# A change to a kernel

A Trainium2 kernel in raw Bass for eight cores. Each change is traced through the code before it is run; then its result is given, and at the end why.

## The inputs

From the reference program:

~~~python
D_MODEL = 1024
BATCH = 16
SEQ = 2048
DEPTH = 1
MOBA_HEADS = 8
MOBA_HEAD_DIM = 64
MOBA_BLOCK = 256
MOBA_TOPK = 3
MOBA_Q_CHUNK = 16
MOBA_WIDTH = MOBA_HEADS * MOBA_HEAD_DIM
DIFF_HEADS = 4
DIFF_HEAD_DIM = 64
DIFF_Q_BLOCK = 128
DIFF_WIDTH = DIFF_HEADS * 2 * DIFF_HEAD_DIM
N_BRANCHES = 2
IN_COLS = 3 * MOBA_WIDTH + 3 * DIFF_WIDTH + N_BRANCHES * D_MODEL
D_FF = -(-8 * D_MODEL // (3 * 256)) * 256
NORM_EPS = 1e-6
SUBLN_EPS = 1e-5
ALIBI_MAX_BIAS = 8.0
NEG = -1e30
def setup_inputs(seed: int = 0) -> dict:
    key = jax.random.key(seed)
    ks = jax.random.split(key, 17)
    L, D = DEPTH, D_MODEL
    def normal(k, shape, scale):
        return jax.random.normal(k, shape, dtype=jnp.float32) * scale
    def gain(k, n):
        return 1.0 + normal(k, (L, n), 0.05)
    return {
        'x': normal(ks[0], (BATCH, SEQ, D), 1.0),
        'norm_mix_pre_g': gain(ks[1], D),
        'w_in': normal(ks[2], (L, D, IN_COLS), D ** -0.5),
        'w_branch_a': normal(ks[3], (L, MOBA_WIDTH, D), MOBA_WIDTH ** -0.5),
        'w_branch_b': normal(ks[4], (L, DIFF_WIDTH, D), DIFF_WIDTH ** -0.5),
        'lam_q1': normal(ks[5], (L, DIFF_HEAD_DIM), 0.1),
        'lam_k1': normal(ks[6], (L, DIFF_HEAD_DIM), 0.1),
        'lam_q2': normal(ks[7], (L, DIFF_HEAD_DIM), 0.1),
        'lam_k2': normal(ks[8], (L, DIFF_HEAD_DIM), 0.1),
        'diff_subln_g': gain(ks[9], 2 * DIFF_HEAD_DIM),
        'w_out': normal(ks[10], (L, D, D), D ** -0.5),
        'norm_mix_post_g': gain(ks[11], D),
        'norm_ffn_pre_g': gain(ks[12], D),
        'w_gate': normal(ks[13], (L, D, D_FF), D ** -0.5),
        'w_up': normal(ks[14], (L, D, D_FF), D ** -0.5),
        'w_down': normal(ks[15], (L, D_FF, D), D_FF ** -0.5),
        'norm_ffn_post_g': gain(ks[16], D),
    }
~~~

## The kernel

This version passes the check below. Parts that the changes do not touch are left out, as marked.

~~~python
import numpy as np
import ml_dtypes
import concourse.bass as bass
import concourse.mybir as mybir
from concourse.bass_utils import run_bass_kernel_spmd
F32 = mybir.dt.float32
BF16 = mybir.dt.bfloat16
AF = mybir.ActivationFunctionType
ALU = mybir.AluOpType
AX = mybir.AxisListType
T = 2048
D = 1024
# ... lines 13 to 17 left out
MBANK = ((0, 1, 5, 2), (3, 4, 6, 7))
LOWEST = -3.0e38
class Arena:
# ... lines 21 to 25 left out
    def alloc(self, name, shape, dtype):
        nbytes = 2 if dtype == BF16 else 4
        sz = nbytes
        for s in shape[1:]:
            sz *= s
        off = self.ptr
        self.ptr = (off + sz + 31) // 32 * 32
        assert self.ptr <= self.top, ("SBUF overflow", name, self.ptr, self.top)
        self.n += 1
        return self.nc.alloc_sbuf_tensor_at("%s_%d" % (name, self.n), list(shape), dtype, offset=off)
    def mark(self):
        return self.ptr
    def reset(self, m):
        self.ptr = m
# ... lines 40 to 45 left out
def _host_consts():
# ... lines 47 to 50 left out
    hi = (256 * (pos // 256)).astype(np.float32)
    lo = (pos % 256).astype(np.float32)
# ... lines 53 to 85 left out
        self.g, self.mp, self.c, self.n, self.ch = g, mp, c, n, ch
        self.first, self.last = n == 0, n == c
# ... lines 88 to 91 left out
UNITS = [u for g in range(8) for u in group_units(g)]
NU = len(UNITS)
CHUNK_END = [0] * 128
# ... lines 95 to 103 stand in the diff
    return step[:3] if step[0] in PARTS else step
def opens(step):
    return step[0] in SINGLE or (step[0] in PARTS and step[3] == 0)
def closes(step):
    return step[0] in SINGLE or (step[0] in PARTS and step[3] == PARTS[step[0]] - 1)
def proj(kind, g, c):
    return [(kind, g, c, p) for p in range(PARTS[kind])]
def guard(g, a, qts):
    return [("gr", g, a, qt, pc) for qt in qts for pc in range(qt // 4 + 1)]
def spread(steps, lo, hi):
    return [(lo + (hi - lo) * i / len(steps), st) for i, st in enumerate(steps)]
# ... lines 115 to 119 left out
    for half, lo, hi in ((0, 5, 13), (1, 14, 30)):
        steps = guard(0, 0, range(8 * half, 8 * half + 8))
        for i, st in enumerate(steps):
# ... lines 123 to 127 left out
EARLY = [st for slot in EARLY_SLOTS for st in slot]
class Pass:
    def __init__(self, eng, bank, prev):
        self.eng, self.bank, self.prev, self.number = eng, bank, prev, 0
def columns(n):
# ... lines 133 to 142 stand in the diff
        self.free, self.holder = {5: 0.0, 6: 0.0, 7: 0.0}, {5: None, 6: None, 7: None}
# ... lines 144 to 149 stand in the diff
        self.table[key] = Pass(eng, bank, self.holder[bank])
        self.holder[bank] = key
    def number(self, step):
        n = self.table[pass_key(step)]
        self.count[n.eng] += 1
        n.number = self.count[n.eng]
    def take_early(self):
        bank = 7
        for step in EARLY:
# ... lines 159 to 167 left out
        for half in range(2):
            self.done["rows", 0, 0, half] = 0.0
    def needs(self, step):
        kind = step[0]
        if kind == "qk":
            u = UNITS[step[1]]
            out = [("exp", step[1] - 3)] if step[1] >= 3 else []
            return out + ([("rows", u.g, u.mp, u.c // 4)] if u.n == 0 else [])
# ... lines 176 to 182 stand in the diff
                return []
            out = [("qk" if kind != "v" else "pv", 72 * (g - 1) - 1)] if g >= 2 else []
            return out + [("nt", r) for r in range(4 * c, 4 * c + 4) if self.first] + [("wsl", g)]
        if kind == "ks":
            return [("hs", 7)] if self.first else []
        if kind == "gi":
            return [("ks", step[1]), ("q", step[1], step[3]), ("bias", step[1])]
# ... lines 190 to 218 left out
        self.busy[eng] = max(self.busy[eng], t) + dur
        return self.busy[eng] + self.SEM
    def bias_rows(self, g):
        done = self.done
        if 2 <= g < 8 and ("mt", g - 1, 0, 1) in done and ("qk", 72 * (g - 1) - 1) in done:
            done["bias", g] = max(done["mt", g - 1, 0, 1], done["qk", 72 * (g - 1) - 1]) + 4.5
    def place(self, step):
        self.order.append(step)
        done, kind, t = self.done, step[0], self.start(step)
# ... lines 228 to 254 left out
        elif kind == "hs":
            done[step] = self.after("dve", t, 2.29)
        else:
            if opens(step):
                bank = min(self.free, key=lambda i: self.free[i])
                self.register(step, bank)
                self.free[bank] = 1e9
# ... lines 262 to 268 stand in the diff
                self.number(step)
                dur = {"q": 1.19, "k": 1.19, "v": 0.6, "mt": 0.27, "yt": 0.6, "gr": 0.155 + 0.00105 * width,
                       "ks": 0.3, "nt": 1.03}.get(kind, 0.69)
                end = self.after(n.eng, self.pe + self.TO_PSUM, dur)
# ... lines 273 to 279 stand in the diff
                    done["read", step[1]] = self.pe
    def queues(self):
        done = self.done
        qs = {name: [] for name in ("nx", "nt", "hs", "proj", "gate", "gr", "yt", "qk", "pv")}
        for g in range(8):
            done["wsl", g] = 0.0
        if self.first:
# ... lines 287 to 293 stand in the diff
        for g in range(8):
# ... lines 295 to 312 stand in the diff
            lag = 6.3 if is_diff(g) else 3.3
            qs["yt"] += [(at + 72 + (36 + (b + 1) * (2 * b + 3) if b < 3 else 72) + lag, ("yt", g, b)) for b in range(4)]
# ... lines 315 to 326 stand in the diff
            return late + (50 if self.busy["act"] - self.pe < self.ACT_LEAD else 5)
        if name == "gr":
            return late + (35 if self.busy["dve"] - self.pe < self.DVE_LEAD else 3.2)
        return late + 40 if name == "pv" else late + 30 if name in ("gate", "yt") else 0.88 * late + 10
    def beside(self, qs, i):
# ... lines 332 to 334 left out
        if qs["nx"]:
            r = qs["nx"][0][1][1]
            waiting = qs["nt"] and ("hn", qs["nt"][0][1][1]) in self.done
            if (r < 2 or ("nt", r - 2) in self.table) and not (6 + 2.7 * r > self.pe + 3 and waiting):
# ... lines 339 to 349 left out
    def run(self):
        qs = self.queues()
        i = 0
        while any(qs.values()) or self.later:
# ... lines 354 to 356 left out
            for name, queue in qs.items():
                if name in ("nx", "hs") or not queue:
                    continue
                at, step = queue[0]
# ... lines 361 to 410 left out
    for seq in range(nseq):
        out += [("o", seq, k) for k in range(16)]
        for half in range(2):
# ... lines 414 to 417 left out
def build(nseq=2):
    nc = bass.Bass("TRN2", target_bir_lowering=False)
    def din(name, shape, dt=F32):
        return nc.dram_tensor(name, list(shape), dt, kind="ExternalInput").ap()
# ... lines 422 to 443 left out
    w_in_r4 = w_in.rearrange("(kc p) (a n) -> p kc a n", p=128, n=128)
# ... lines 445 to 450 left out
    ar = Arena(nc, nc.sbuf_base, nc.sbuf_top)
    ps = nc.alloc_psum_tensor("ps", [128, 8, 512], F32)
# ... lines 453 to 463 left out
    TST = [ar.alloc("tst", [128, D], F32) for _ in range(2)]
# ... lines 465 to 478 left out
    REG = [ar.alloc("reg", [128, 8, T], BF16) for _ in range(2)]
# ... lines 480 to 483 left out
    wgu_mark = ar.mark()
    WGU = [ar.alloc("wgu", [128, 8, 512], BF16) for _ in range(2)]
# ... lines 486 to 491 stand in the diff
    ar.reset(work)
    QK.append([ar.alloc("qk", [128, T], BF16) for _ in range(4)])
    VV.append(ar.alloc("vv", [128, 16, 130], BF16))
    PBF = [ar.alloc("pbf", [128, 512], BF16) for _ in range(NPB)]
    WSL.append(ar.alloc("wsl", [128, 8, 384], BF16))
# ... lines 497 to 504 left out
    ind = [ar.alloc("ind", [65, 512], BF16) for _ in range(4)]
# ... lines 506 to 519 left out
    WM = [ar.alloc("wm", [128, 24, 128], BF16) for _ in range(2)]
# ... lines 521 to 530 left out
    SA = [ar.alloc("sa", [128, 512], F32) for _ in range(2)]
    SB_ = [ar.alloc("sb", [128, 512], F32) for _ in range(2)]
    assert ar.mark() <= merge_end
    TA = [TST[0][:, 512 * i:512 * i + 512] for i in range(2)]
    TB = [TST[1][:, 512 * i:512 * i + 512] for i in range(2)]
# ... lines 536 to 541 left out
    sem = nc.alloc_semaphore
# ... lines 543 to 554 left out
    s_rs = sem("row_scales")
# ... lines 556 to 562 stand in the diff
    s_pdve = sem("passes_done_for_dve")
    s_eact = sem("passes_emptied_by_act")
    s_edve = sem("passes_emptied_by_dve")
# ... lines 566 to 569 left out
    s_qk = sem("scores")
    s_exp = sem("probabilities")
    s_pv = sem("weighted_sums")
    s_rl = sem("sum_reciprocals")
    s_fin = sem("chunks_normalised")
# ... lines 575 to 579 left out
    s_yt = sem("last_y_transposed")
    s_ytc = sem("last_y_copied")
    s_wm = [sem("merge_weights_%d" % i) for i in range(2)]
    s_wo = sem("w_out_loaded")
    s_mm = sem("merge_gate_products")
    s_mb = sem("merge_branch_products")
    s_sg = sem("merge_gates")
    s_mt = sem("merged_steps")
# ... lines 588 to 612 left out
    def rows_loaded(e, what, seq, k):
        rows, sem_, value = rows_landed(what, seq, k)
# ... lines 615 to 617 left out
        what, seq, k = LOADS[i]
# ... lines 619 to 630 left out
        half, r = divmod(n - 16, 52)
# ... lines 632 to 634 left out
    def emptied(e, seq, key):
        e.wait_ge(*emptying(seq, key))
    def emptying(seq, key):
        n = PLAN[seq].table[key]
        return (s_eact if n.eng == "act" else s_edve), BASE[seq][n.eng] + n.number
    def made(e, seq, key):
        e.wait_ge(*making(seq, key))
    def making(seq, key):
        n = PLAN[seq].table[key]
        return (s_pact if n.eng == "act" else s_pdve), BASE[seq][n.eng] + n.number
    def down_read(e, seq, t):
# ... lines 646 to 651 stand in the diff
        def norm_transposes(seq, k, bank):
# ... lines 653 to 660 left out
        def y_transposes(seq, g, b, bank):
            psb = ps[:, bank, :].bitcast(BF16)
            for t in range(4):
                ins = e.transpose(out=psb[:, t * 128:(t + 1) * 128], in_=YG[g % 2][:, 4 * b + t, :], identity=ident[:])
                if t == 0 and is_diff(g):
                    ins._wait_ge(s_dy, 32 * seq + 8 * (g // 2) + 2 * b + 2)
                elif t == 0:
                    ins._wait_ge(s_fin, 128 * seq + 16 * g + 8 + 2 * b + 2)
            return ins
# ... lines 670 to 680 left out
        def scores(seq, what):
# ... lines 682 to 689 left out
            for j, (col, q0, nq) in enumerate(u.parts):
# ... lines 691 to 693 left out
                if us >= 3 and j == 0:
                    ins._wait_ge(s_exp, us - 2)
                if u.last:
                    ins = e.matmul(ps[:, sb, col:col + 128], lhsT=ident[:], rhs=negtri[:], start=False, stop=True)
            ins.then_inc(s_qk, 1)
        def weighted_sum(seq, what):
            u = UNITS[what]
            us = seq * NU + what
            chs = 128 * seq + u.ch
            pb = PBF[us % NPB]
            acc = accumulators(u.ch)
            v0, w = (0, 129) if is_diff(u.g) else ((0, 65), (65, 65))[u.mp]
# ... lines 706 to 714 stand in the diff
                e.wait_ge(s_fin, chs - 1)
            begun = not u.first
            for j, (col, q0, nq) in enumerate(u.parts):
                for t in range(q0 // 128, 2):
                    pc = col + t * 128 - q0
                    ins = e.matmul(acc[:, t, 0:w], lhsT=pb[:, pc:pc + 128],
                                   rhs=VV[u.g % 2][:, 2 * u.n + j, v0:v0 + w], start=not begun,
                                   stop=u.last and j == t, skip_group_check=True)
                    if j == 0 and t == 0:
                        ins._wait_ge(s_exp, us + 1)
                    begun = True
            ins.then_inc(s_pv, 1)
        def attention_pass(seq, step):
            kind, g = step[0], step[1]
            hT = REG[seq % 2]
# ... lines 730 to 732 left out
            free = None
            if opens(step) and n.prev:
                free = emptying(seq, n.prev)
# ... lines 736 to 739 left out
            if kind in ("q", "k"):
                _, _, c, part = step
                if part == 0:
                    if g == 0 and seq == 0:
# ... lines 744 to 759 stand in the diff
                    ins = e.matmul(ps[:, bank, i * 128:(i + 1) * 128], lhsT=hT[:, kc, tt * 128:(tt + 1) * 128],
                                   rhs=w[:, kc, 256:384], start=(kc == 0), stop=(kc == 7))
# ... lines 762 to 768 stand in the diff
                        ins = e.matmul(ps[:, bank, 0:8], lhsT=w[:, kc, 128:256], rhs=hsx[:, h, kc, :],
                                       start=(kc == 0 and h == 0), stop=(kc == 7 and h == 1))
                        if kc == 0 and h == 0 and free:
                            ins._wait_ge(*free)
# ... lines 773 to 779 stand in the diff
                if a == 0 and c == 2:
                    e.wait_ge(s_qkx[p], 64 * (4 * seq + g // 2 + 1))
                if a == 0:
                    emptied(e, seq, ("q", g, c))
                ins = e.matmul(ps[0:72, bank, :], lhsT=diffw[a][:, :], rhs=QK[p][a][0:72, c * 512:(c + 1) * 512],
                               start=True, stop=True)
                if free:
                    ins._wait_ge(*free)
            elif kind == "gm":
                _, _, a, c = step
                if free:
                    e.wait_ge(*free)
                for hh in range(2):
                    cs = slice(hh * 256, (hh + 1) * 256)
                    ins = e.matmul(ps[0:72, bank, cs], lhsT=pairsum[:, 2 * c + hh, :], rhs=ind[2 * a + c - 2][:, cs],
                                   start=True, stop=True)
                    if hh == 0:
                        ins._wait_ge(*emptying(seq, ("gi", g, a, c)))
            elif kind == "gr":
# ... lines 799 to 813 left out
                if free:
                    ins._wait_ge(*free)
# ... lines 816 to 818 left out
            elif kind == "yt":
                if free:
                    e.wait_ge(*free)
                ins = y_transposes(seq, g, step[2], bank)
            elif kind == "nt":
                if free:
                    e.wait_ge(*free)
                ins = norm_transposes(seq, step[1], bank)
            else:
                _, _, a, hf = step
# ... lines 829 to 835 stand in the diff
            if closes(step):
                ins.then_inc(s_pact if n.eng == "act" else s_pdve, 1)
        e.wait_ge(s_ident, 16)
        for seq in range(nseq):
            hT, yT = REG[seq % 2], REG[1 - seq % 2]
            for step in PLAN[seq].order:
                if step[0] == "qk":
                    scores(seq, step[1])
                elif step[0] == "pv":
# ... lines 845 to 883 stand in the diff
            h2T = hT
            for k in range(16):
                for hf in range(2):
                    for kc in range(8):
# ... lines 888 to 891 left out
                        elif hf == 0 and kc == 0:
                            ins._wait_ge(s_mt, 96 * seq + (93 if k == 0 else 96))
# ... lines 894 to 897 left out
            for entry in FFN[seq]:
# ... lines 899 to 909 left out
                elif kind == "gu":
# ... lines 911 to 919 left out
                    cs = slice(half * 1024 + c2 * 512, half * 1024 + (c2 + 1) * 512)
# ... lines 921 to 948 left out
        ins = e.activation(out=junk[:], in_=src, func=AF.Square, accum_out=ss[:, 0:1])
        ins._wait_ge(s_source, value)
        ins.then_inc(s_done, 1)
        ins = e.activation(out=ss[:, 1:2], in_=ss[:, 0:1], func=AF.Ln, scale=1.0 / D, bias=epsD[:, 0:1])
        ins._wait_ge(s_done, 3 * k + 1)
        ins.then_inc(s_done, 1)
        ins = e.activation(out=ss[:, 1:2], in_=ss[:, 1:2], func=AF.Exp, scale=-0.5)
        ins._wait_ge(s_done, 3 * k + 2)
        ins.then_inc(s_done, 1)
    def program_act(e):
        e.wait_ge(s_cset, 3)
        def norm_scale(seq, k):
# ... lines 961 to 963 left out
            rows, s_rows, landed = rows_landed("n", seq, k)
# ... lines 965 to 981 left out
        def empty_pass(seq, step):
# ... lines 983 to 987 left out
            cs = slice(a * 512, (a + 1) * 512)
# ... lines 989 to 991 left out
            full = making(seq, pass_key(step))
            if kind == "q":
                e.activation(out=q[0][0:64, cs], in_=ps[0:64, bank, :], func=AF.Copy, scale=0.125)._wait_ge(*full)
                ins = e.activation(out=q[1][0:64, cs], in_=ps[64:128, bank, :], func=AF.Copy, scale=0.125)
            elif kind == "k":
                e.activation(out=q[2][0:64, cs], in_=ps[0:64, bank, :], func=AF.Copy)._wait_ge(*full)
                ins = e.activation(out=q[3][0:64, cs], in_=ps[64:128, bank, :], func=AF.Copy)
            elif kind == "v":
                ins = e.activation(out=VV[g % 2][:, 4 * a:4 * a + 4, 1:129],
                                   in_=ps[:, bank, :].rearrange("p (t d) -> p t d", t=4), func=AF.Copy)
                ins._wait_ge(*full)
            elif kind == "yt":
                ins = y_copy(seq, g, a, bank)
                ins._wait_ge(*full)
            else:
                ins = e.activation(out=mrow[a][step[3]], in_=ps[0:16, bank, :].bitcast(BF16)[:, 0:128], func=AF.Copy)
                ins._wait_ge(*full)
            ins.then_inc(s_eact, 1)
        for seq in range(nseq):
            for step in PLAN[seq].order:
# ... lines 1012 to 1017 left out
                elif kind == "qk":
                    us = seq * NU + step[1]
                    w = UNITS[step[1]].width
                    if us >= NPB:
                        e.wait_ge(s_pv, us - NPB + 1)
                    ins = e.activation(out=PBF[us % NPB][:, 0:w], in_=ps[:, us % 3, 0:w], func=AF.Exp)
                    ins._wait_ge(s_qk, us + 1)
                    ins.then_inc(s_exp, 1)
                elif kind == "fb":
                    ch = step[1]
# ... lines 1028 to 1031 left out
                    for t in range(2):
                        ins = e.activation(out=dSQ[:, t, :], in_=dY[:, 2 * c + t, :], func=AF.Square,
                                           accum_out=dSS[f % 2][:, t:t + 1])
                        if t == 0:
                            ins._wait_ge(s_fin, 128 * seq + ch + 1)
                        ins.then_inc(s_dq, 1)
                    ins = e.activation(out=dRS[f % 4][:], in_=dSS[f % 2][:], func=AF.Ln, scale=1.0 / 128,
                                       bias=epsS[:, 0:1])
                    ins._wait_ge(s_dq, 2 * f + 2)
                    ins.then_inc(s_drs, 1)
                    ins = e.activation(out=dRS[f % 4][:], in_=dRS[f % 4][:], func=AF.Exp, scale=-0.5, bias=ln08[:, 0:1])
                    ins._wait_ge(s_drs, 2 * f + 1)
# ... lines 1044 to 1061 stand in the diff
                row_scale(e, ps[:, pair(k):pair(k) + 2, :].rearrange("p b n -> p (b n)"), 16 * seq + k, SSO, s_ors,
                          s_op, 16 * seq + k + 1)
# ... lines 1064 to 1105 left out
        ins = e.tensor_tensor(out=tst[:], in0=tst[:], in1=resid, op=ALU.add)
        ins._wait_ge(s_done, 3 * k + 2)
        ins.then_inc(s_done, 1)
    def program_dve(e):
# ... lines 1110 to 1112 left out
        def first_constants():
            for sl in range(2):
                e.memset(pmax[sl][:], LOWEST).then_inc(s_vv1, 1)
                e.memset(nmax[sl][:], 0.0).then_inc(s_vv1, 1)
            e.memset(VV[0][:, :, 0:130:129], 1.0).then_inc(s_vv1, 1)
        def second_constants():
# ... lines 1119 to 1126 stand in the diff
                x_k, gain, hn = XFIRST[k], GAF, HNF[k % 2]
            else:
# ... lines 1129 to 1164 left out
        def negated_maxima(seq, step):
# ... lines 1166 to 1169 left out
            ins._wait_ge(*emptying(seq, ("gr", g, a, 8 * b + 7, 2 * b + 1)))
            ins.then_inc(s_nm, 1)
            ins = e.tensor_scalar(out=nmax[a][:, b, 0:8], in0=rm, scalar1=-1.0, scalar2=None, op0=ALU.mult)
            ins._wait_ge(s_nm, 3 * m + 1)
            ins.then_inc(s_nm, 1)
            ins = e.scalar_tensor_tensor(out=nmax[a][:, b, 8:16], in0=rm, scalar=-1.0, in1=nmax[a][:, b, 0:8],
                                         op0=ALU.mult, op1=ALU.subtract)
            ins._wait_ge(s_nm, 3 * m + 2)
# ... lines 1178 to 1184 stand in the diff
            if kind == "nt":
                ins = e.tensor_copy(out=REG[0][:, :, g * 128:(g + 1) * 128],
                                    in_=ps[:, bank, :].bitcast(BF16).rearrange("p (k t) -> p k t", k=8))
                ins._wait_ge(*full)
                ins.then_inc(s_edve, 1)
            elif kind == "gr":
# ... lines 1191 to 1193 left out
                ins._wait_ge(*full)
                ins.then_inc(s_edve, 1)
            elif kind == "ks":
                e.wait_ge(*full)
                e.tensor_copy(out=ksum[0][:], in_=ps[0:64, bank, 0:8])
                e.tensor_copy(out=ksum[1][:], in_=ps[64:128, bank, 0:8]).then_inc(s_edve, 1)
                emptied(e, seq, step)
                for i in range(2):
                    e.tensor_tensor(out=diffw[i][0:64, 0:64].rearrange("p (n m) -> p n m", m=8),
# ... lines 1203 to 1208 stand in the diff
                                      scalar2=None, op0=ALU.is_gt)
                ins._wait_ge(*full)
                ins.then_inc(s_edve, 1)
            else:
# ... lines 1213 to 1216 left out
                ins._wait_ge(*full)
                ins.then_inc(s_edve, 1)
        def finish_chunk(seq, ch):
            g, mp, c = ch // 16, (ch % 16) // 8, ch % 8
            chs = 128 * seq + ch
            acc = accumulators(ch)
# ... lines 1223 to 1227 left out
            ins._wait_ge(s_pv, seq * NU + CHUNK_END[ch])
            ins.then_inc(s_rl, 1)
            if not is_diff(g):
# ... lines 1231 to 1234 left out
                ins.then_inc(s_fin, 1)
            elif mp == 0:
# ... lines 1237 to 1241 left out
                ins.then_inc(s_fin, 1)
            else:
# ... lines 1244 to 1249 left out
                e.wait_ge(s_fin, chs - 7)
                ins = e.scalar_tensor_tensor(out=dY[:, 2 * c, :], in0=acc[:, 0, 1:129],
                                             scalar=rlam[c % 2][:, 0:1], in1=dY[:, 2 * c, :],
                                             op0=ALU.mult, op1=ALU.add)
                ins._wait_ge(s_dl, f + 1)
                e.scalar_tensor_tensor(out=dY[:, 2 * c + 1, :], in0=acc[:, 1, 1:129],
                                       scalar=rlam[c % 2][:, 1:2], in1=dY[:, 2 * c + 1, :],
                                       op0=ALU.mult, op1=ALU.add).then_inc(s_fin, 1)
# ... lines 1258 to 1264 stand in the diff
                    norm_rows(0, step[1])
                elif kind == "hs":
                    block_sum(0, step[1])
                elif kind == "lam":
                    e.wait_ge(s_lamt, 16)
                    lamtv = lamt[:].rearrange("p (a b d) -> p a b d", a=2, b=2)
                    e.tensor_tensor(out=lamp[:].rearrange("p (a d) -> p a d", a=2), in0=lamtv[:, :, 0, :],
                                    in1=lamtv[:, :, 1, :], op=ALU.mult).then_inc(s_lam, 1)
# ... lines 1273 to 1287 left out
            for step in range(32):
                j, c = divmod(step, 4)
# ... lines 1290 to 1300 stand in the diff
            e.wait_ge(s_mt, 96 * (seq + 1))
# ... lines 1302 to 1311 left out
            for entry in FFN[seq]:
# ... lines 1313 to 1317 left out
                elif kind == "nt" and seq + 1 < nseq and what % 2 == 1:
                    block_sum(seq + 1, what // 2)
                elif kind == "es":
                    e.wait_ge(s_gu, 176 * (seq + 1))
# ... lines 1322 to 1328 stand in the diff
                    empty_pass(seq + 1, what)
                elif kind == "gu":
                    half = (used - 16) // 52
                    f, c2 = divmod(what, 2)
# ... lines 1333 to 1352 left out
            if seq + 1 < nseq:
# ... lines 1354 to 1369 stand in the diff
            e.dma_start(out=wm[:, 4:8, :], in_=w_b_r[:, :, js:js + 128]).then_inc(s_wm[j % 2], 16)
            e.dma_start(out=wm[:, 8:16, :], in_=w_in_r[:, :, 3072 + js:3072 + js + 128]).then_inc(s_wm[j % 2], 16)
            e.dma_start(out=wm[:, 16:24, :], in_=w_in_r[:, :, 4096 + js:4096 + js + 128]).then_inc(s_wm[j % 2], 16)
        def gate_up_weights(fp):
            w = WGU[fp % 2]
            e.dma_start(out=w[:, :, 0:256], in_=w_gate_r[:, :, 256 * fp:256 * fp + 256]).then_inc(s_wgu[fp % 2], 16)
            e.dma_start(out=w[:, :, 256:512], in_=w_up_r[:, :, 256 * fp:256 * fp + 256]).then_inc(s_wgu[fp % 2], 16)
        def diff_outputs(seq, g):
            if g >= 2:
                made(e, seq, ("yt", g - 2, 3))
            for c in range(8):
                f = 32 * seq + 8 * (g // 2) + c
                ins = e.tensor_tensor(out=dYG[c % 2][:], in0=dY[:, 2 * c:2 * c + 2, :],
                                      in1=gsub[:].unsqueeze(1).to_broadcast([128, 2, 128]), op=ALU.mult)
                ins._wait_ge(s_fin, 128 * seq + 16 * g + 8 + c + 1)
                ins.then_inc(s_dg, 1)
                e.wait_ge(s_dg, f + 1)
                ins = e.tensor_tensor(out=YG[g % 2][:, 2 * c:2 * c + 2, :], in0=dYG[c % 2][:],
# ... lines 1388 to 1398 stand in the diff
            next_weights(seq, 3)
# ... lines 1400 to 1406 left out
                e.dma_start(out=woT[:, 4 * hf:4 * hf + 4, :], in_=w_out_r[:, 4 * hf:4 * hf + 4, :]).then_inc(s_wo, 16)
# ... lines 1408 to 1419 stand in the diff
                for fp in range(NFP):
                    if fp >= 2 or half == 1:
                        e.wait_ge(s_gu, 2 * (base + max(0, 4 * (fp - 1))))
                        gate_up_weights(fp)
                    if half == 0:
                        e.dma_start(out=Wd[:, 2 * fp:2 * fp + 2, :],
                                    in_=w_down_r[:, 2 * fp:2 * fp + 2, :]).then_inc(s_wd, 16)
# ... lines 1427 to 1433 stand in the diff
            hA, hB = (8 + g // 2, 8 + g // 2) if is_diff(g) else (g - 1, g)
            q = QK[g % 2]
            if g >= 2:
                e.wait_ge(s_qk, seq * NU + 72 * (g - 1))
            for i, src in enumerate((c_qx[hA], c_qx[hB])):
# ... lines 1439 to 1457 left out
            e.dma_start(out=XIN[i % 3][:], in_=src[seq, k * 128:(k + 1) * 128, :]).then_inc(s_x[i % 3], 16)
# ... lines 1459 to 1469 stand in the diff
            e.wait_ge(s_dn, 16 * seq)
# ... lines 1471 to 1557 left out
~~~

## The check

Each version is built for the chip and then run in the instruction-level simulator with its race detector on. The run must end, and the outputs must be finite and agree with the reference within bounds. A version can fail by a data race, a semaphore race, a deadlock, NaN or inf, wrong values, a read of memory that it has not written, or a refusal by the build. The simulator fills memory that was never written with NaN and refuses most reads of bytes that still belong to an earlier tile.

## Change 1, to the kernel above

~~~diff
--- before.py
+++ after.py
@@ -95,9 +95,18 @@
 for _i, _u in enumerate(UNITS):
     CHUNK_END[_u.ch] = _i + 1
 AHEAD = 2
-PARTS = {"q": 4, "k": 4, "v": 8}
+PARTS = {"q": 4, "k": 4, "v": 8, "ge": 4}
 SINGLE = ("ks", "gi", "gm", "gr", "mt", "yt", "nt")
-EMPTIED_BY_DVE = ("ks", "gi", "gm", "gr", "nt")
+EMPTIED_BY_DVE = ("ks", "gi", "gm", "gr", "nt", "ge")
+EARLY_GATES = 5
+GATE_ORDER = [0, 1, 2, 5, 3, 6, 4] + list(range(7, 32))
+GATE_PLACE = {step: i for i, step in enumerate(GATE_ORDER)}
+def merge_order():
+    out = [("gate", 5), ("branch", 0), ("y", 0), ("gate", 6)] + [("branch", k) for k in range(1, 6)]
+    for k in range(7, 32):
+        out += [("gate", k), ("branch", k - 1)]
+    return out + [("branch", 31)]
+MERGE_ORDER = merge_order()
 def is_pass(step):
     return step[0] in PARTS or step[0] in SINGLE
 def pass_key(step):
@@ -133,10 +142,13 @@
     return 0.0035 + 0.000416 * n
 class Schedule:
     SEM, TO_PSUM = 0.10, 0.27
-    ACT_LEAD, DVE_LEAD, READY = 0.31, 1.14, 0.02
-    PROJ_EARLY, OTHER_EARLY = 11.06, 29.0
+    PLACES = {True: (0.317, 1.56, 0.012, 23.136, 39.177, -0.179, 30.398, 63.033, 36.0, 71.935, 6.738, 31.512, 36.597, 40.001),
+              False: (0.273, 1.341, 0.009, 26.821, 41.385, 3.672, 38.37, 56.447, 42.332, 66.575, 6.894, 22.702, 39.679, 12.361)}
     def __init__(self, first):
         self.first = first
+        (self.ACT_LEAD, self.DVE_LEAD, self.READY, self.PROJ_EARLY, self.OTHER_EARLY, self.QK_FROM, self.QK_TO, self.V_TO,
+         guard_a, guard_b, self.GUARD_HALF, self.GUARD_SPAN, mask_a, mask_b) = self.PLACES[first]
+        self.GUARD_FROM, self.MASK_LAG = (guard_a, guard_b), (mask_a, mask_b)
         self.order, self.table, self.count = [], {}, {"act": 0, "dve": 0}
         self.pe, self.busy = 0.0, {"act": 0.0, "dve": 0.0, "pool": 0.0}
         self.done = {("nm", -1, 0, 0): 0.0}
@@ -144,6 +156,9 @@
         self.later = []
         if not first:
             self.take_early()
+            self.busy["act"], self.busy["dve"], self.free[5] = 2.0, 5.1, 3.5
+            done = self.done
+            done["acc", 0], done["acc", 1] = 0.0, 3.5
     def register(self, step, bank):
         key = pass_key(step)
         eng = "dve" if step[0] in EMPTIED_BY_DVE else "act"
@@ -176,7 +191,11 @@
         if kind == "pv":
             u = UNITS[step[1]]
             out = [("exp", step[1]), ("v", u.g, u.n // 2)]
+            if u.first and u.ch < 2 and not self.first:
+                out.append(("acc", u.ch))
             return out + ([("fin", u.ch - 2)] if u.first and u.ch >= 2 else [])
+        if kind == "ge":
+            return [] if step[3] else [("pv", 503)]
         if kind in PARTS:
             _, g, c, part = step
             if part:
@@ -262,7 +281,7 @@
             n = self.table[pass_key(step)]
             width = min(512, 128 * (step[3] + 1) - 512 * step[4]) if kind == "gr" else 512
             diagonal = columns(128) if kind == "gr" and step[4] == step[3] // 4 else 0
-            self.pe = t + {"q": 2 * columns(512), "k": 2 * columns(512), "v": 4 * columns(128), "ks": 0.5,
+            self.pe = t + {"ge": 2 * columns(512), "q": 2 * columns(512), "k": 2 * columns(512), "v": 4 * columns(128), "ks": 0.5,
                            "gi": columns(512), "gm": 2 * columns(256), "gr": columns(width) + diagonal,
                            "mt": columns(128), "yt": 4 * columns(128), "nt": 8 * columns(128)}[kind]
             if closes(step):
@@ -273,7 +292,7 @@
                 self.free[n.bank] = end
                 done[pass_key(step)] = self.after(n.eng, 0.0, 0.55) if kind == "ks" else end
                 if kind == "mt":
-                    done[("rows",) + step[1:]] = end + 3.6
+                    done[("rows",) + step[1:]] = end + 3.9
                     if step[2:] == (0, 1):
                         self.bias_rows(step[1] + 1)
                 if kind == "nt":
@@ -287,7 +306,7 @@
             qs["nx"] = [(-99, ("nx", r)) for r in range(16)]
             qs["nt"] = [(-99, ("nt", r)) for r in range(16)]
             qs["hs"] = [(2 * n, ("hs", n)) for n in range(8)]
-            done["wsl", 0], done["wsl", 1], done["bias", 0], done["bias", 1] = 16.0, 30.0, 28.0, 60.0
+            done["wsl", 0], done["wsl", 1], done["bias", 0], done["bias", 1] = 22.0, 60.0, 24.0, 60.0
             qs["proj"] += [(-8, st) for c in range(4) for kind in "qkv" for st in proj(kind, 0, c)]
         else:
             done["wsl", 1], done["bias", 0], done["bias", 1] = 8.0, 0.0, 4.0
@@ -295,18 +314,18 @@
             at = 72 * (g - 1)
             if g >= 1:
                 qk = [st for c in range(4) for kind in "qk" for st in proj(kind, g, c)]
-                qs["proj"] += spread(qk, at + 0.5, at + 29.85)
-                qs["proj"] += spread([st for c in range(4) for st in proj("v", g, c)], at + 29.85, at + 66.71)
+                qs["proj"] += spread(qk, at + self.QK_FROM, at + self.QK_TO)
+                qs["proj"] += spread([st for c in range(4) for st in proj("v", g, c)], at + self.QK_TO, at + self.V_TO)
             if not is_diff(g):
                 qs["gate"].append((at + 3.2, ("ks", g)))
-                for a, lag in ((0, 37.3), (1, 41.8)):
+                for a, lag in enumerate(self.MASK_LAG):
                     for i, c in enumerate((2, 3)):
                         qs["gate"] += [(at + lag + 0.9 * i, ("gi", g, a, c)), (at + lag + 2.2 + 0.9 * i, ("gm", g, a, c))]
             for a in range(2):
                 if g == 0 and a == 0 and not self.first:
                     continue
-                begin = -60 if g == 0 and a == 0 else at + 36.0 if a == 0 else at + 72.1
-                for half, lo, hi in ((0, 0.0, 11.0), (1, 11.0, 35.5)):
+                begin = -60 if g == 0 and a == 0 else at + self.GUARD_FROM[a]
+                for half, lo, hi in ((0, 0.0, self.GUARD_HALF), (1, self.GUARD_HALF, self.GUARD_SPAN)):
                     steps = guard(g, a, range(8 * half, 8 * half + 8))
                     qs["gr"] += spread(steps, begin + lo, begin + hi) if begin > -60 else [(-6, st) for st in steps]
                     qs["gr"] += [(begin + hi, ("nm", g, a, half)), (begin + hi + 1.6, ("mt", g, a, half))]
@@ -315,12 +334,15 @@
         qs["gate"].sort(key=lambda p: p[0])
         qs["yt"].sort(key=lambda p: p[0])
         qs["yt"].pop()
+        qs["ge"] = [(10 ** 6, st) for i in range(EARLY_GATES) for half in range(2) for st in proj("ge", i, half)]
         qs["qk"] = [(i - AHEAD, ("qk", i)) for i in range(NU)]
         qs["pv"] = [(i, ("pv", i)) for i in range(NU)]
         return qs
     def rank(self, name, step, late):
         if step[0] == "mt":
             return 100
+        if name == "ge":
+            return -1000
         if name == "nt":
             return 90
         if name == "qk":
@@ -486,6 +508,8 @@
     sg_mark = ar.mark()
     SG = [ar.alloc("sg", [128, 512], F32) for _ in range(2)]
     ar.reset(wgu_mark)
+    GST = [[ar.alloc("gates", [128, 512], F32) for _ in range(2)] for _ in range(EARLY_GATES)]
+    ar.reset(wgu_mark)
     QK = [[ar.alloc("qk", [128, T], BF16) for _ in range(4)]]
     assert ar.mark() == sg_mark
     VV = [ar.alloc("vv", [128, 16, 130], BF16)]
@@ -556,7 +580,9 @@
     s_hn = sem("normed_rows")
     s_tr = sem("transposed")
     s_trc = sem("transposes_copied")
+    s_ind = sem("indicator_ones")
     s_vv1 = sem("ones_beside_v")
+    s_wf = [sem("first_weights_%d" % i) for i in range(3)]
     s_wsl = [sem("group_weights_%d" % i) for i in range(2)]
     s_qkx = [sem("bias_rows_%d" % i) for i in range(2)]
     s_pact = sem("passes_done_for_act")
@@ -646,6 +672,8 @@
         e.wait_ge(s_pt, 3 * (16 * (seq - 1) + t) + 2)
     def transposed(e, sems, seq, k):
         e.wait_ge(sems, 16 * (seq - 1) + k + 1)
+    def weights_landed(e, seq, g):
+        e.wait_ge(s_wsl[g % 2], 48 * (4 * seq + g // 2 + g % 2))
     def accumulators(ch):
         return ps[:, 3 + ch % 2, :].rearrange("p (t d) -> p t d", t=2)
     def program_pe(e):
@@ -706,9 +734,9 @@
             if u.mp == 0 and u.n == u.c and u.c % 2 == 0:
                 emptied(e, seq, ("v", u.g, u.c // 2))
             if what == 0:
-                e.wait_ge(s_vv1, 12 * seq + 5)
+                e.wait_ge(s_vv1, 8 * seq + 5)
             if what == 72:
-                e.wait_ge(s_vv1, 12 * seq + 12)
+                e.wait_ge(s_vv1, 8 * seq + 8)
             if seq >= 1 and u.ch < 2 and u.first:
                 down_read(e, seq, 14 + u.ch % 2)
             if u.first and chs >= 2:
@@ -744,16 +772,30 @@
                         emptied(e, 0, ("nt", 4 * c + 3))
                     elif g == 0:
                         transposed(e, s_trc, seq, 4 * c + 3)
-                    if kind == "q" and c == 0:
-                        e.wait_ge(s_wsl[p], 48 * (4 * seq + g // 2 + 1))
+                    if c == 0 and seq == 0 and g == 0:
+                        e.wait_ge(s_wf["qk".index(kind)], 16)
+                    elif kind == "q" and c == 0:
+                        weights_landed(e, seq, g)
                 w0 = 0 if kind == "q" else 128
                 for kc in (2 * part, 2 * part + 1):
                     ins = e.matmul(ps[:, bank, :], lhsT=w[:, kc, w0:w0 + 128], rhs=hT[:, kc, c * 512:(c + 1) * 512],
                                    start=(kc == 0), stop=(kc == 7))
                     if kc == 0 and free:
                         ins._wait_ge(*free)
+            elif kind == "ge":
+                _, i, half, part = step
+                j, c = divmod(i, 4)
+                if c == 0 and half == 0 and part == 0:
+                    e.wait_ge(s_wm[j], 64 * (4 * seq + 1))
+                for kc in (2 * part, 2 * part + 1):
+                    ins = e.matmul(ps[:, bank, :], lhsT=WM[j][:, 8 + 8 * half + kc, :],
+                                   rhs=hT[:, kc, c * 512:(c + 1) * 512], start=(kc == 0), stop=(kc == 7))
+                    if kc == 0 and free:
+                        ins._wait_ge(*free)
             elif kind == "v":
                 _, _, c, part = step
+                if c == 0 and part == 0 and seq == 0 and g == 0:
+                    e.wait_ge(s_wf[2], 16)
                 i = part // 2
                 tt = 4 * c + i
                 for kc in range(4 * (part % 2), 4 * (part % 2) + 4):
@@ -762,7 +804,7 @@
                     if part == 0 and kc == 0 and free:
                         ins._wait_ge(*free)
             elif kind == "ks":
-                e.wait_ge(s_wsl[p], 48 * (4 * seq + g // 2 + 1))
+                weights_landed(e, seq, g)
                 e.wait_ge(s_hs, 10 * (seq + 1))
                 for kc in range(8):
                     for h in range(2):
@@ -773,7 +815,8 @@
             elif kind == "gi":
                 _, _, a, c = step
                 if g == 1 and a == 0 and c == 2:
-                    e.wait_ge(s_vv1, 12 * seq + 12)
+                    e.wait_ge(s_vv1, 8 * seq + 8)
+                    e.wait_ge(s_ind, 4 * (seq + 1))
                     e.wait_ge(s_ac, 32 * (seq + 1))
                 if c == 2:
                     e.wait_ge(s_ks, 8 * seq + 2 * (g // 2) + a + 1)
@@ -829,7 +872,7 @@
                 if free:
                     e.wait_ge(*free)
                 if g == 0 and a == 0 and hf == 0:
-                    e.wait_ge(s_vv1, 12 * seq + 5)
+                    e.wait_ge(s_vv1, 8 * seq + 5)
                 ins = e.transpose(out=ps[0:80, bank, :].bitcast(BF16)[:, 0:128], in_=nmax[a][:, hf, :],
                                   identity=ident[:])
                 ins._wait_ge(s_nm, 3 * (2 * (16 * seq + 2 * g + a) + hf + 1))
@@ -845,39 +888,36 @@
                     weighted_sum(seq, step[1])
                 elif is_pass(step):
                     attention_pass(seq, step)
-            e.wait_ge(s_exp, NU * (seq + 1))
             e.wait_ge(s_eact, BASE[seq + 1]["act"])
             e.wait_ge(s_edve, BASE[seq + 1]["dve"])
-            for step in range(33):
-                if step < 32:
-                    j, c = divmod(step, 4)
-                    i = 32 * seq + step
-                    banks = MBANK[step % 2]
-                    cs = slice(c * 512, (c + 1) * 512)
+            for kind, step in MERGE_ORDER:
+                j, c = divmod(step, 4)
+                i = 32 * seq + step
+                banks = MBANK[step % 2]
+                cs = slice(c * 512, (c + 1) * 512)
+                if kind == "y":
+                    e.wait_ge(s_fin, 128 * (seq + 1))
+                    y_transposes(seq, 7, 3, MBANK[1][0]).then_inc(s_yt, 1)
+                elif kind == "gate":
                     if c == 0:
                         e.wait_ge(s_wm[j % 2], 64 * (4 * seq + j // 2 + 1))
                     for half in range(2):
                         for kc in range(8):
                             ins = e.matmul(ps[:, banks[2 + half], :], lhsT=WM[j % 2][:, 8 + 8 * half + kc, :],
                                            rhs=hT[:, kc, cs], start=(kc == 0), stop=(kc == 7))
-                            if step >= 2 and half == 0 and kc == 0:
-                                ins._wait_ge(s_sg, 2 * (i - 1))
+                            if step >= 7 and half == 0 and kc == 0:
+                                ins._wait_ge(s_sg, 64 * seq + 2 * GATE_PLACE[step - 2] + 2)
                         ins.then_inc(s_mm, 1)
-                if step >= 1:
-                    j, c = divmod(step - 1, 4)
-                    i = 32 * seq + step - 1
-                    banks = MBANK[(step - 1) % 2]
-                    cs = slice(c * 512, (c + 1) * 512)
+                else:
+                    if step == 0:
+                        e.wait_ge(s_exp, NU * (seq + 1))
                     if step == 1:
-                        e.wait_ge(s_fin, 128 * (seq + 1))
-                        y_transposes(seq, 7, 3, MBANK[1][0]).then_inc(s_yt, 1)
-                    if step == 2:
                         e.wait_ge(s_ytc, seq + 1)
                     for half in range(2):
                         for kc in range(4):
                             ins = e.matmul(ps[:, banks[half], :], lhsT=WM[j % 2][:, 4 * half + kc, :],
                                            rhs=yT[:, 4 * half + kc, cs], start=(kc == 0), stop=(kc == 3))
-                            if step >= 3 and half == 0 and kc == 0:
+                            if step >= 2 and half == 0 and kc == 0:
                                 ins._wait_ge(s_mt, 3 * (i - 1))
                     ins.then_inc(s_mb, 1)
             e.wait_ge(s_wo, 32 * (seq + 1))
@@ -1044,18 +1084,21 @@
                     ins.then_inc(s_drs, 1)
                 elif is_pass(step):
                     empty_pass(seq, step)
-            for step in range(32):
+            for step in GATE_ORDER:
                 i = 32 * seq + step
-                banks = MBANK[step % 2]
-                if step >= 2:
-                    e.wait_ge(s_mt, 3 * (i - 1))
-                ins = e.activation(out=SA[i % 2][:], in_=ps[:, banks[2], :], func=AF.Sigmoid)
-                ins._wait_ge(s_mm, 2 * i + 1)
-                ins.then_inc(s_sg, 1)
-                ins = e.activation(out=SB_[i % 2][:], in_=ps[:, banks[3], :], func=AF.Sigmoid)
-                ins._wait_ge(s_mm, 2 * i + 2)
-                ins.then_inc(s_sg, 1)
-                if step == 0:
+                for half in range(2):
+                    if step < EARLY_GATES:
+                        raw, out = GST[step][half][:], GST[step][half]
+                        full = emptying(seq, ("ge", step, half))
+                    else:
+                        raw, out = ps[:, MBANK[step % 2][2 + half], :], (SA, SB_)[half][step % 2]
+                        full = s_mm, 2 * ((32 - EARLY_GATES) * seq + step - EARLY_GATES) + half + 1
+                    if step >= 7 and half == 0:
+                        e.wait_ge(s_mt, 3 * (i - 1))
+                    ins = e.activation(out=out[:], in_=raw, func=AF.Sigmoid)
+                    ins._wait_ge(*full)
+                    ins.then_inc(s_sg, 1)
+                if step == 5:
                     e.wait_ge(s_yt, seq + 1)
                     y_copy(seq, 7, 3, MBANK[1][0]).then_inc(s_ytc, 1)
             for k in range(16):
@@ -1119,8 +1162,6 @@
             e.memset(VV[1][:, :, 0:130:129], 1.0).then_inc(s_vv1, 1)
             for sl in range(2):
                 e.memset(diffw[sl][:], 0.0).then_inc(s_vv1, 1)
-            for i in range(4):
-                e.memset(ind[i][64:65, :], 1.0).then_inc(s_vv1, 1)
         def norm_rows(seq, k):
             kk = 16 * seq + k
             if seq == 0:
@@ -1178,7 +1219,7 @@
             ins.then_inc(s_nm, 1)
         def empty_pass(seq, step):
             n = PLAN[seq].table[pass_key(step)]
-            if n.eng != "dve":
+            if n.eng != "dve" or not closes(step):
                 return
             kind, g, bank = step[0], step[1], n.bank
             full = making(seq, pass_key(step))
@@ -1203,6 +1244,10 @@
                                     in0=ksum[i][:].unsqueeze(1).to_broadcast([64, 8, 8]),
                                     in1=ksum[i][:].unsqueeze(2).to_broadcast([64, 8, 8]),
                                     op=ALU.subtract).then_inc(s_ks, 1)
+            elif kind == "ge":
+                ins = e.tensor_copy(out=GST[g][step[2]][:], in_=ps[:, bank, :])
+                ins._wait_ge(*full)
+                ins.then_inc(s_edve, 1)
             elif kind == "gi":
                 _, _, a, c = step
                 ins = e.tensor_scalar(out=ind[2 * a + c - 2][0:64, :], in0=ps[0:64, bank, :], scalar1=0.0,
@@ -1258,7 +1303,7 @@
         first_constants()
         for seq in range(nseq):
             second_constants()
-            e.wait_ge(s_vv1, 12 * (seq + 1))
+            e.wait_ge(s_vv1, 8 * (seq + 1))
             for step in PLAN[seq].order:
                 kind = step[0]
                 if kind == "nx":
@@ -1290,11 +1335,12 @@
                 i = 32 * seq + step
                 banks = MBANK[step % 2]
                 k2 = i % 2
-                e.wait_ge(s_sg, 2 * i + 2)
-                ins = e.tensor_tensor(out=TA[k2], in0=ps[:, banks[0], :], in1=SA[k2][:], op=ALU.mult)
+                gate_a, gate_b = GST[step] if step < EARLY_GATES else (SA[k2], SB_[k2])
+                e.wait_ge(s_sg, 64 * seq + 2 * GATE_PLACE[step] + 2)
+                ins = e.tensor_tensor(out=TA[k2], in0=ps[:, banks[0], :], in1=gate_a[:], op=ALU.mult)
                 ins._wait_ge(s_mb, i + 1)
                 ins.then_inc(s_mt, 1)
-                e.tensor_tensor(out=TB[k2], in0=ps[:, banks[1], :], in1=SB_[k2][:], op=ALU.mult).then_inc(s_mt, 1)
+                e.tensor_tensor(out=TB[k2], in0=ps[:, banks[1], :], in1=gate_b[:], op=ALU.mult).then_inc(s_mt, 1)
                 ins = e.tensor_tensor(out=mT[:, j, c * 512:(c + 1) * 512], in0=TA[k2], in1=TB[k2], op=ALU.add)
                 ins._wait_ge(s_mt, 3 * i + 2)
                 ins.then_inc(s_mt, 1)
@@ -1322,7 +1368,7 @@
                     e.wait_ge(s_act, 88 * (seq + 1))
                     e.wait_ge(s_hn, 16 * (seq + 2))
                     first_constants()
-                    e.wait_ge(s_vv1, 12 * (seq + 1) + 5)
+                    e.wait_ge(s_vv1, 8 * (seq + 1) + 5)
                 elif kind == "early" and what[0] == "nm":
                     negated_maxima(seq + 1, what)
                 elif kind == "early" and is_pass(what):
@@ -1354,16 +1400,17 @@
                 e.wait_ge(s_dn, 16 * (seq + 1))
         all_end(e)
     def program_pool(e):
-        def group_weights(g):
+        def group_weights(g, s_w):
             a0 = 12 + g // 2 if is_diff(g) else g // 2
             for i3 in range(3):
                 e.dma_start(out=WSL[g % 2][:, :, i3 * 128:(i3 + 1) * 128],
-                            in_=w_in_r4[:, :, a0 + 4 * i3, :]).then_inc(s_wsl[g % 2], 16)
+                            in_=w_in_r4[:, :, a0 + 4 * i3, :]).then_inc(s_w[i3], 16)
         def next_weights(seq, g):
             made(e, seq, ("v", g - 2, 3))
             if not is_diff(g):
                 made(e, seq, ("ks", g - 2))
-            group_weights(g)
+            e.wait_ge(s_qk, seq * NU + 72 * (g - 2) + 16)
+            group_weights(g, [s_wsl[g % 2]] * 3)
         def merge_weights(j):
             wm, js = WM[j % 2], 128 * j
             e.dma_start(out=wm[:, 0:4, :], in_=w_a_r[:, :, js:js + 128]).then_inc(s_wm[j % 2], 16)
@@ -1388,11 +1435,14 @@
                                       in1=dRS[f % 4][:].unsqueeze(2).to_broadcast([128, 2, 128]), op=ALU.mult)
                 ins._wait_ge(s_drs, 2 * f + 2)
                 ins.then_inc(s_dy, 1)
-        group_weights(0)
+        group_weights(0, s_wf)
         e.wait_ge(s_hn, 8)
         for seq in range(nseq):
             e.wait_ge(s_dn, 16 * seq)
-            group_weights(1)
+            group_weights(1, [s_wsl[1]] * 3)
+            for i in range(4):
+                e.memset(ind[i][64:65, :], 1.0).then_inc(s_ind, 1)
+            e.wait_ge(s_ind, 4 * (seq + 1))
             next_weights(seq, 2)
             e.wait_ge(s_ac, 32 * (seq + 1))
             diff_outputs(seq, 0)
@@ -1408,12 +1458,13 @@
             merge_weights(0)
             merge_weights(1)
             diff_outputs(seq, 6)
-            e.wait_ge(s_pv, seq * NU + 504)
-            gate_up_weights(0)
-            gate_up_weights(1)
             for j in range(2, 8):
                 e.wait_ge(s_mb, 32 * seq + 4 * (j - 2) + 4)
                 merge_weights(j)
+                if j == 3:
+                    e.wait_ge(s_mt, 3 * (32 * seq + EARLY_GATES))
+                    gate_up_weights(0)
+                    gate_up_weights(1)
             e.wait_ge(s_op, 16 * (seq + 1))
             for half in range(2):
                 base = 44 * (2 * seq + half)
@@ -1427,7 +1478,7 @@
             if seq + 1 < nseq:
                 e.wait_ge(s_hn, 16 * (seq + 2))
                 e.wait_ge(s_tr, 16 * (seq + 1))
-                group_weights(0)
+                group_weights(0, [s_wsl[0]] * 3)
         all_end(e)
     def program_sp(e):
         def bias_rows(seq, g):
@@ -1459,11 +1510,13 @@
         first_rows(0)
         e.dma_start(out=GAF[:], in_=g_pre.partition_broadcast(128)).then_inc(s_ga, 16)
         e.dma_start(out=ident[:], in_=c_ident).then_inc(s_ident, 16)
-        for k in range(1, 6):
+        for k in range(1, 5):
             first_rows(k)
         e.dma_start(out=negtri[:], in_=c_negtri).then_inc(s_negtri, 16)
         bias_rows(0, 0)
-        for k in range(6, 16):
+        for k in range(5, 16):
+            if k in (5, 7, 9):
+                e.wait_ge(s_wf[(k - 5) // 2], 16)
             first_rows(k)
         e.dma_start(out=lamt[:], in_=lamv.partition_broadcast(128)).then_inc(s_lamt, 16)
         for seq in range(nseq):
~~~

### Trace

1. The hunks, in order.
- Constants: `PARTS` gains "ge" with 4 parts, emptied by DVE; `EARLY_GATES = 5`, `GATE_ORDER`, `GATE_PLACE`, `MERGE_ORDER`.
- `PLACES`: two tuples of 14 numbers set the schedule for the first and the later sequence, including `MASK_LAG`.
- `__init__`, `needs`, `place`, `queues`, `rank`: acc 0/1 and ge entries, new places.
- `GST`: ten [128,512] F32 tiles from `wgu_mark`.
- New semaphores `s_ind`, `s_wf[3]`; `weights_landed`; `s_vv1` goes from 12 to 8 per sequence.
- PE: first weights, ge pass, merge loop over `MERGE_ORDER`. ACT: sigmoids in `GATE_ORDER`. DVE: ge copy, merge inputs.
- Pool: indicator memsets, per-part weight semaphores, later gate/up loads. SP: `s_wf` waits between row loads.

2. `s_vv1`. `first_constants` gives 2+2+1 = 5. `second_constants` keeps VV[1] and two diffw, 3 more. The total is 8, so 8*seq+5 and 8*seq+8 agree with it.

3. Weights. Group 0 of sequence 0 goes to `s_wf`, 16 each. `s_wsl[0]` then gets 48 for g=2, and `48 * (4 * seq + g // 2 + g % 2)` gives 48; g=6 gives 144; sequence 1, g=0 gives 192, the fourth load. Odd: g=1 gives 48, g=7 gives 192, sequence 1 g=1 gives 240. All counts agree. The SP waits on `s_wf` depend only on loads Pool issues before its first wait. No cycle.

4. GST memory. Ten tiles take 20480 bytes. WGU is 16384 and SG 4096, so GST covers exactly those. It overlaps QK[0] (16384) and the first 4096 bytes of VV[0] (4160). Does the DVE copy into GST cross reads of group 6? `full` is the ge pass on PE, placed after pv 503, and the Trainium skill (TensorE) says matmuls start and complete in program order. Closed. Are WGU loads ordered after GST reads? `e.wait_ge(s_mt, 3 * (32 * seq + EARLY_GATES))` needs 15, which is step 4's third increment. Closed.

5. Merge loop on PE: gate 5 (banks 6,7), branch 0 (banks 0,1), y (bank 3), gate 6 (banks 5,2), branch 1 (3,4), and so on. Gate 5 follows the `s_eact`/`s_edve` totals. Branch 0 waits for all `s_exp`, which also covers bank 2 before gate 6. y waits `s_fin`; branch 1 waits `s_ytc`. Gate 7 waits for step 5's place 3: 64*seq+8, the eighth sigmoid. Gate 8 waits for step 6's place 5: 12. Branch 2 waits `s_mt` 3, step 0 done, banks 0 and 1 free. Gate 31 waits step 29, place 29: 60. Good.

6. ACT order 0,1,2,5,3,6,4,7. `s_mm` for step 5 is 54*seq+1 and +2; 27 gate steps per sequence give 54. Step 7 into SA[1] waits `s_mt` 18, step 5 done. The y copy at step 5 follows gate 5, and PE issues y after branch 0, which waits only on exps. DVE step 3 waits 10, step 4 waits 14. For step 0 the sums 2 fit. No cycle: branch 2 needs DVE step 0, which needs sigmoids 0 and branch 0.

7. WM. ge waits `64 * (4 * seq + 1)` on WM[0] and WM[1]. Merge weights j=2 wait for branch 3, after every gate on WM[0] of j=0. Closed.

8. Indicator rows. Pool writes `ind[i][64:65, :]`, legal SBUF; DVE writes rows 0:64. The reader is gm, and PE waits `s_ind` only under `if g == 1 and a == 0 and c == 2`. Is that gi always the first one of group 1? This depends on the gate queue's order.

9. Gate queue. `for a, lag in enumerate(self.MASK_LAG)` appends at `at + lag + 0.9 * i`, and `qs["gate"].sort(key=lambda p: p[0])` sorts by it. For the first sequence the lags are 36.597 and 40.001: a=0 first. For later sequences the last two of the tuple are 39.679 and 12.361. With g=1, at=0: ks 3.2; gi a=1 c=2 at 12.361, c=3 at 13.261; gm a=1 at 14.561 and 15.461; gi a=0 c=2 only at 39.679. `run` takes `queue[0]` of each queue, so in sequence 1 (`nseq=2`) every a=1 gi and gm precedes its a=0 partner.

10. What waits does that leave for ("gi", 1, 1, 2) in sequence 1? On PE:
- `if g == 1 and a == 0 and c == 2` skips `s_vv1`, `s_ind`, `s_ac`.
- `if c == 2` gives `s_ks`, 8+0+1+1 = 10, from DVE.
- `if a == 0 and c == 2: e.wait_ge(s_qkx[p], 64 * (4 * seq + g // 2 + 1))` is skipped; that was 320.
- `if a == 0: emptied(e, seq, ("q", g, c))` is skipped.
- `free` is the previous holder of its bank only.

The matmul then reads `QK[p][a][0:72, c * 512:(c + 1) * 512]`. Rows 0:64 are written by ACT's q copy (`q[1][0:64, cs]`), rows 64:72 are beyond that copy and lie under the `bias_rows` DMA counted by `s_qkx`.

11. Could something else order these? `needs` for gi holds ("q", g, c) and ("bias", g), but those are modelled times in the planner; they choose a place in the order and emit no wait. For the q copy, a later `s_exp` wait or bank wait may happen to cover it, since ACT is strict FIFO; that depends on the order. For the bias rows the writer is a DMA. The Trainium skill (DMA) says only the full completion count shows the data landed, so a PE wait on ACT or DVE progress does not by itself cover it. A wait on `s_qkx` for group 1 elsewhere would have to precede the gi: gr for g=1, a=0 starts from at+42.332, and the group's own scores from unit 72, queued from 70. Both sit well behind 12.361. The lines of `attention_pass` before the kind test are left out; nothing printed supplies it.

12. The same gap repeats for g=3, 5, 7 of sequence 1: `bias_rows` waits `s_qk` and issues its DMAs, and the a=1 gi waits for none of them. For g=1 the a=1 gm can also read `ind[2][64:65]` without the `s_ind` wait. In sequence 0 the lags keep a=0 first, so the waits there still serve.

13. Forecast. Counts, memory reuse and merge order hold. The fault is the reversed mask order in the second sequence: gi a=1 reads bias rows of QK with no wait on their DMA, and possibly the q rows too. It does not depend on timing for being unordered, so the race detector should name it before any comparison of values. Remaining doubt lies in left-out lines that might wait on `s_qkx` earlier.

Verdict before the run: it fails with a data race (chance of passing: 14 in 100).

### Result

The version failed with a data race.

~~~text
RaceCondition: Single-core race (core 0)
READ(ind_90_132) without proper synchronization with prior op WRITE(ind_90_132) which is Pool instruction #194, but this READ is only synchronized with Pool instructions through #106.
Prior Instruction I-1082 :  PL Memset out=[dt.bfloat16@ind_90_132_set+32768:[[512, 1], [1, 512]]] mode=Const constant=16256  update:S[indicator_ones]++1
Current Instruction I-12369 :  PE Matmult wait:S[passes_emptied_by_dve]>=786 out=[dt.float32@ps_set+3584:[[4096, 72], [1, 256]]] in=[dt.bfloat16@ind_90_132_set:[[512, 65], [1, 256]], dt.bfloat16@pairsum_82_124_set+288:[[576, 65], [1, 72]]] start_tensor_calc=True stop_tensor_calc=True tile_size=(128, 128) tile_position=(0, 0) 
~~~

## Trying a fix

Step 12 already found this. `ps_set+3584` is bank 7, and `pairsum` offset 288 is 4 * 72, so c=2, hh=0. The read is the a=1 gm of the second sequence, on `ind[2]`, with Pool's memset #194 unawaited. The gi waits must serve whichever half comes first.

~~~diff
--- before.py
+++ after.py
@@ -815,5 +815,5 @@
             elif kind == "gi":
                 _, _, a, c = step
-                if g == 1 and a == 0 and c == 2:
+                if g == 1 and c == 2:
                     e.wait_ge(s_vv1, 8 * seq + 8)
                     e.wait_ge(s_ind, 4 * (seq + 1))
@@ -821,8 +821,7 @@
                 if c == 2:
                     e.wait_ge(s_ks, 8 * seq + 2 * (g // 2) + a + 1)
-                if a == 0 and c == 2:
+                if c == 2:
                     e.wait_ge(s_qkx[p], 64 * (4 * seq + g // 2 + 1))
-                if a == 0:
-                    emptied(e, seq, ("q", g, c))
+                emptied(e, seq, ("q", g, c))
                 ins = e.matmul(ps[0:72, bank, :], lhsT=diffw[a][:, :], rhs=QK[p][a][0:72, c * 512:(c + 1) * 512],
                                start=True, stop=True)
~~~

Every gi with c=2 now waits for the indicator rows, the constants and the bias rows, and every gi waits for its q copy, so both mask orders are covered. No count changes. The planner already places gi after q, ks and bias. The risk is a deadlock if left-out lines issue the `s_ac` or `s_qkx` loads late in the second sequence, or a further order-dependent wait among the left-out lines. Chance of passing: 77 in 100.

The patched version passed the check.

The pass confirms that the wait before whichever mask half comes first cures the reported race; the patched version was not run on a chip. The `s_qkx` and q-pass waits for a=1 were not tested alone. They give up only a `gi` running ahead of those writers, and the retuned mask order stays. The forecast's "Every gi with c=2 now waits for the indicator rows, the constants" is false: that holds under `g == 1`.

## Why change 1 failed

The deciding rule comes from the Trainium skill (overview): engines run in parallel and are ordered only by semaphores, and unsynchronised access to the same memory is a real hazard. Before the change DVE wrote the ones row and waited `12 * (seq + 1)` before its passes, so the `gm` wait on a DVE pass covered the row, and a=0 also came first. With neither left, a chip could read a stale row; this was not run on one.

The trace in hindsight. The verdict before the run was right. Step 9 decided it, by running the new lags through the sort, and step 12 named the reported pair. Step 13 is false where it says of the `gi` read of the bias rows "the race detector should name it": the detector named the `gm` read of `ind`.

Step 11 is false where it takes the guards' places for PE's order ("Both sit well behind 12.361"). DVE passes in the first sequence come to 16+640+4+16+16+10 = 702, so the awaited count is the second sequence's 84th. Group 0 has 80 `gr` passes and only one `ks` precedes this `gi` in the gate queue, so at least two `gr` passes of group 1 came before it.

The bias-row and q-row faults of steps 10 to 12 are not shown by the message and rest partly on left-out lines of `attention_pass`. The pass does not settle whether they were real, since the patched version waits on `s_qkx` and on the q pass for both halves.

To carry over. When a constant's writer moves to another engine and a retuned schedule can reorder two halves, check that the guarding wait sits before whichever half comes first in every sequence, and what the old writer's engine order had supplied.
